# A change to a kernel

A Trainium2 kernel in Tile. Each change is traced through the code before it is run; then its result is given, and at the end why.

## The inputs

From the reference program:

~~~python
D_MODEL = 1024
BATCH = 1
SEQ = 512
DEPTH = 2
CHUNK = 64
Q_BLOCK = 128
PLE_DIM = 256
RMS_EPS = 1e-6
SB_HEADS = 8
SB_HEAD_DIM = 64
SB_WIDTH = SB_HEADS * SB_HEAD_DIM
DA_HEADS = 4
DA_HEAD_DIM = 64
DA_V_DIM = 2 * DA_HEAD_DIM
DA_QK_WIDTH = DA_HEADS * 2 * DA_HEAD_DIM
DA_WIDTH = DA_HEADS * DA_V_DIM
ROPE_THETA = 500000.0
ROPE_DIM = DA_HEAD_DIM // 4
N_GROUPS = 4
EXPERTS_PER_GROUP = 8
N_EXPERTS = N_GROUPS * EXPERTS_PER_GROUP
TOP_K = 2
EXPERT_HIDDEN = 256
MOE_BLOCK = 256
IN_SIZES = (SB_WIDTH, SB_WIDTH, SB_WIDTH, DA_QK_WIDTH, DA_QK_WIDTH, DA_WIDTH, D_MODEL, D_MODEL)
IN_WIDTH = sum(IN_SIZES)
IN_OFFSETS = tuple(int(o) for o in np.cumsum(IN_SIZES)[:-1])
DEPTH_2 = 1
EPS = 1e-6
D_FF = 2816
MLA_HEADS = 8
MLA_Q_RANK = 384
MLA_KV_RANK = 256
MLA_NOPE = 64
MLA_ROPE = 32
MLA_V = 64
MLA_THETA = 10000.0
MLA_WIDTH = MLA_HEADS * MLA_V
DIL_HEADS = 8
DIL_HEAD_DIM = 64
DIL_PATTERNS = ((128, 1), (512, 4), (2048, 16))
DIL_WIDTH = DIL_HEADS * DIL_HEAD_DIM
def setup_inputs(seed=0):
    out = dict(first_inputs(seed))
    for name, value in second_inputs(seed + 1).items():
        if name != "x":
            out[name + "_2"] = value
    return out
def setup_inputs(seed=0):
    import zlib
    import numpy as np
    out = dict(_drawn_inputs(seed))
    spreads = {}
    factors = {'b_router_group': 3.806, 'g_ple': 4.359, 'q_norm_g_2': 6.069, 'ffn2_post_g_2': 3.583}
    for name, (base, spread) in spreads.items():
        noise = np.random.default_rng([zlib.crc32(name.encode()), seed]).standard_normal(out[name].shape)
        drawn = base * np.exp(spread * noise) if base else spread * noise
        out[name] = __import__('jax').numpy.asarray(drawn.astype(out[name].dtype))
    for name, factor in factors.items():
        out[name] = (out[name] * factor).astype(out[name].dtype)
    return out
~~~

## The kernel

This version passes the check below. Parts that the changes do not touch are left out, as marked.

~~~python
import math
from contextlib import ExitStack
from itertools import chain
import ml_dtypes
import numpy as np
import concourse.bass as bass
from concourse import mybir
F = mybir.dt.float32
R = mybir.dt.float32r
BF = mybir.dt.bfloat16
I32 = mybir.dt.int32
U32 = mybir.dt.uint32
# ... lines 13 to 15 left out
S = 512
NT = 4
D = 1024
KT = 8
DEPTH = 2
EPS = 1e-6
NE = 32
CAP = 64
ROUNDS = S // CAP
NRAW, NMORE = 3, 5
NSPLIT = 2
# ... lines 27 to 56 left out
    tiles = lambda a: a.reshape(NT, 128, S).transpose(1, 0, 2)
# ... lines 58 to 60 left out
def layouts(i):
# ... lines 62 to 67 left out
    vec, at = [], {}
    def col(name, v):
        c = _cols(v)
        at[name] = (sum(x.shape[1] for x in vec), c.shape[1])
# ... lines 72 to 85 left out
    wi, br, wo, pg, pw, wr, ex = [], [], [], [], [], [], []
    two = lambda t: t.reshape(-1, 2, 128, t.shape[2]).transpose(0, 2, 1, 3).reshape(-1, 128, 2 * t.shape[2])
    for l in range(DEPTH):
# ... lines 89 to 97 left out
        wi.append(two(t[o1]))
        a, b = _stat(i["w_br_a"][l], 4), _stat(i["w_br_b"][l], 4)
        br.append(two(_pair(a, b)))
        for dst, n in ((wo, "w_o"), (pg, "w_ple_gate")):
            t = _stat(i[n][l], KT)
            dst.append(two(t))
        pw.append(_stat(i["w_ple"][l], 2).transpose(1, 0, 2).reshape(128, 2048))
        wr.append(_mov(np.concatenate([i["w_router_group"][l], i["w_router_expert"][l]], axis=1), KT))
        gu = np.concatenate([i["w_exp_gate"][l].reshape(NE, KT, 128, 256), i["w_exp_up"][l].reshape(NE, KT, 128, 256)],
                            axis=3).transpose(0, 2, 1, 3).reshape(NE, 128, 4096)
        dn = i["w_exp_down"][l].reshape(NE, 2, 128, 1024).transpose(0, 2, 1, 3).reshape(NE, 128, 2048)
        ex.append(np.concatenate([gu, dn], axis=2).reshape(NE, 128, 3, 2048).transpose(0, 2, 1, 3))
    o["w_in"], o["w_br"] = f(np.stack(wi)), f(np.stack(br))
    o["w_o"], o["w_pg"], o["w_pw"], o["w_rt"], o["w_ex"] = (f(np.stack(v)) for v in (wo, pg, pw, wr, ex))
# ... lines 112 to 118 left out
    sw = np.concatenate([kr[:, 16:32], kr[:, 0:16]], axis=1)
    t = np.concatenate([ckv, kr, sw, np.zeros((D, 64), w.dtype), cq], axis=1)
# ... lines 121 to 126 left out
    uq = np.concatenate([uq, uq[:, :, 80:96], uq[:, :, 64:80]], axis=2).reshape(384, 1024)
    o["m_uq"] = f(_stat(uq, 3).reshape(2, 4, 128, 384).transpose(0, 2, 1, 3).reshape(2, 128, 1536))
    o["m_ukv"] = f(np.concatenate([_stat(i[n + "_2"][0], 2).transpose(1, 0, 2).reshape(128, 1024) for n in ("w_uk", "w_uv")],
                                  axis=1))
# ... lines 131 to 135 left out
def weave(*parts):
    live = [[g, n, 0] for g, n in parts]
    while live:
        w = min(live, key=lambda w: (w[2] + 0.5) / w[1])
        w[2] += 1
        if next(w[0], live) is live:
            live.remove(w)
class Pool:
    def __init__(self, pool, bufs):
        self.pool, self.bufs = pool, bufs
# ... lines 146 to 164 stand in the diff
        self.t += 1
        if square:
            self.square(t, x)
    def square(self, t, x):
        b, nc = self.b, self.b.nc
        if t == 0:
            self.sum = b.kp.tile([128, S], F, tag="ssq", name=b.name("ssq"), bufs=1)
            nc.scalar.activation(self.sum, x, AF.Square)
        else:
            sq = b.kp.tile([128, S], F, tag="ta", name=b.name("sq"), bufs=2)
            nc.scalar.activation(sq, x, AF.Square)
            if t == KT - 1:
                self.sums = [self.sum, sq]
            else:
                nc.vector.tensor_add(self.sum, self.sum, sq)
    def rstd(self):
        return self.b.rstd(self.sums, D)
class Store:
    def __init__(self, b, out):
        self.b, self.out, self.t = b, out, 0
    def square(self, t, x):
        pass
    def tile(self, x, square=True, quick=False):
        self.b.nc.sync.dma_start(self.out[:, self.t], x)
        self.t += 1
class Build:
    def __init__(self, tc, I, at, taps=None):
        self.tc, self.nc, self.I, self.at, self.taps = tc, tc.nc, I, at, taps
        self.ctx = ExitStack()
        self.uid = 0
        self.cp = self.ctx.enter_context(tc.tile_pool(name="const", bufs=1))
        self.pp = self.ctx.enter_context(tc.tile_pool(name="psum", bufs=1, space=bass.MemoryType.PSUM))
        self.used = [0] * 8
        self.banks(acc=2, s=3, t=3)
        self.dp = self.ctx.enter_context(tc.tile_pool(name="dram", bufs=1, space=bass.MemoryType.DRAM))
        self.xp = self.ctx.enter_context(tc.tile_pool(name="acts", bufs=1))
        self.wp = self.ctx.enter_context(tc.tile_pool(name="weights", bufs=1))
        self.kp = self.ctx.enter_context(tc.tile_pool(name="work", bufs=1))
        self.more, self.turn = None, 0
        self.wide = False
        self.first, self.pieces = None, {}
        self.set_users, self.set_load = [], None
    def name(self, s):
        self.uid += 1
        return f"{s}_{self.uid}"
    def table(self, which):
# ... lines 211 to 213 left out
        if self.set_load is not None and not self.set_users:
# ... lines 215 to 228 left out
    def pool(self, ctx, name, side="left", **bufs):
        return Pool(ctx.enter_context(self.tc.tile_pool(name=self.name(name), bufs=1, side=side, reuse_waits="tile")), bufs)
    def xtile(self, name="x"):
        return self.xp.tile([128, S], F, tag="x", name=self.name(name), bufs=KT)
    def pair(self, name="xs"):
        return (self.xp.tile([128, S], R, tag="xh", name=self.name(name + "h"), bufs=KT),
                self.xp.tile([128, S], R, tag="xl", name=self.name(name + "l"), bufs=KT))
# ... lines 236 to 242 left out
    def ps(self, tag):
        bank = min(self.rings[tag], key=lambda i: self.used[i])
        self.used[bank] = max(self.used) + 1
        return self.pp.tile([128, 512], F, tag=f"bank{bank}", name=self.name(tag), bufs=1)
    def load(self, ap, ring=None):
        if self.first is not None:
            t, self.first = self.first, None
            return t
        if ring is None and self.more is not None:
            self.turn = (self.turn + 1) % (NRAW + NMORE)
        if ring == "more" or (ring is None and self.more is not None and self.turn >= NRAW):
            t = self.more.tile([128, 2048], F, tag="more", name=self.name("more"), bufs=NMORE)
        else:
            t = self.wp.tile([128, 2048], F, tag="raw", name=self.name("raw"), bufs=NRAW)
# ... lines 257 to 259 left out
    def split(self, raw, c0, n, lo_eng=None):
        hi = self.wp.tile([128, 1024], R, tag="whi", name=self.name("whi"), bufs=NSPLIT)
        lo = self.wp.tile([128, 1024], R, tag="wlo", name=self.name("wlo"), bufs=NSPLIT)
        src = raw[:, c0:c0 + n]
        self.nc.scalar.copy(hi[:, :n], src)
        (lo_eng or self.nc.vector).tensor_sub(lo[:, :n], src, hi[:, :n].bitcast(F))
        return hi, lo
    def split512(self, t):
        return [w[:, :512] for w in self.split(t, 0, 512)]
    def parts(self, src, hi, lo, hi_eng=None, lo_eng=None):
        if (hi_eng or self.nc.scalar) is self.nc.scalar:
            self.nc.scalar.copy(hi, src)
        else:
            hi_eng.tensor_copy(hi, src)
        (lo_eng or self.nc.vector).tensor_sub(lo, src, hi.bitcast(F))
    def mm3(self, out, wh, wl, xh, xl, first, last):
        mm = self.nc.tensor.matmul
        mm(out, wh, xh, start=first, stop=False)
        mm(out, wh, xl, start=False, stop=False)
        mm(out, wl, xh, start=False, stop=last)
    def constants(self):
        nc, cp = self.nc, self.cp
        T = lambda shape, dt, name: cp.tile(shape, dt, name=name)
        def ld(name, dt=F, once=False):
            ap = self.I[name]
            t = T(list(ap.shape), dt, "in_" + name) if not once else self.kp.tile([128, 512], F, tag="ta", name=name, bufs=2)
            t = t[:, :ap.shape[1]]
            (nc.scalar if name == "vec" else nc.sync).dma_start(t, ap)
            return t
        self.vec = ld("vec")
        k = ld("k32")
        self.ident, self.swap, self.fold, self.slots = k[:, 0:128], k[:, 128:256], k[:, 256:320], k[:, 320:320 + CAP]
        kb = ld("kbf", BF)
        self.identb, self.notbefore, self.later = kb[:, 0:128], kb[:, 128:256], kb[:, 256:384]
        self.cst, self.brt = ld("cst"), ld("brt")
        tri = ld("tri", once=True)
# ... lines 296 to 303 stand in the diff
        nc.gpsimd.tensor_copy(self.onesr, self.ones)
        nc.gpsimd.tensor_scalar(self.negones, self.ones, -1.0, None, op0=ALU.mult)
        self.lam, self.tabs = [], {}
    def lambdas(self):
        nc = self.nc
        lam = self.kp.tile([128, 512], F, tag="ta", name="lam", bufs=2)
        nc.sync.dma_start(lam, self.I["lam"])
        for l in range(DEPTH):
# ... lines 312 to 315 left out
            nc.vector.tensor_reduce(sm, pr, axis=AX.X, op=ALU.add)
# ... lines 317 to 320 left out
            nc.vector.tensor_scalar(lm[:, 1:2], lm[:, 0:1], init, -1.0, op0=ALU.add, op1=ALU.mult)
            self.lam.append(lm[:, 1:2])
    def angles(self, name, pos, inv, sign, rows, tile):
        nc = self.nc
        ang, ps = tile(F), tile(I32)
        nc.sync.dma_start(ps, self.I[pos])
        nc.vector.tensor_copy(ang, ps)
        col = lambda c: self.cst[:, c:c + 1]
        nc.vector.tensor_scalar(ang, ang, col(inv), None, op0=ALU.mult)
        co, si = tile(F), ps.bitcast(F)
        self.trig(ang, co, si, tile(F), tile(F))
        nc.vector.tensor_scalar(si, si, col(sign), None, op0=ALU.mult)
        if rows is not None:
            nc.vector.tensor_scalar(co, co, col(rows), col(rows + 1), op0=ALU.mult, op1=ALU.add)
# ... lines 335 to 342 left out
    def trig(self, ang, co, si, k, r):
# ... lines 344 to 346 left out
        nc.vector.tensor_scalar(k, k, magic, None, op0=ALU.add)
        nc.vector.tensor_scalar(k, k, -magic, None, op0=ALU.add)
        c1 = 6.28125
        c2 = float(np.float32(np.round((2 * math.pi - c1) * 2.0 ** 21) / 2.0 ** 21))
        c3 = float(np.float32(2 * math.pi - c1 - c2))
        nc.vector.scalar_tensor_tensor(r, k, -c1, ang, op0=ALU.mult, op1=ALU.add)
# ... lines 353 to 371 left out
        V = nc.vector
# ... lines 373 to 379 left out
        V.scalar_tensor_tensor(y, a, 5.0, y, op0=ALU.add, op1=ALU.mult)
# ... lines 381 to 397 left out
        nc.scalar.activation(out, pb, AF.Copy, scale=scale)
        return out
    def dense(self, acc, raw, c0, kt, xs, k0=0, first=True, last=True):
        done = 0
        while done < kt:
            n = min(kt - done, 8)
            wh, wl = self.pieces.pop((id(raw), c0), None) or self.split(raw, c0 + done * 128, n * 128)
            for j in range(n):
                k = done + j
                xh, xl = xs[k0 + k]
                s = slice(j * 128, (j + 1) * 128)
                self.mm3(acc, wh[:, s], wl[:, s], xh, xl, first and k == 0, last and k == kt - 1)
            done += n
# ... lines 411 to 418 left out
        raw = pool.tile([128, 512], F, tag="tsp", name=self.name("raw2"), bufs=2)
# ... lines 420 to 434 left out
    def roped(self, acc, scale, rb, tab, pool, tag):
        nc = self.nc
        T = lambda t: pool.tile([128, 512], F, tag=t, name=self.name(t), bufs=3)
        f, c = T("tsp"), T("ta")
        nc.vector.scalar_tensor_tensor(f, acc, scale, rb, op0=ALU.mult, op1=ALU.mult)
# ... lines 440 to 445 left out
    def both(self, f, pool, tag):
        hi = pool.tile([128, 512], R, tag=tag + "h", name=self.name(tag + "h"), bufs=4)
        lo = pool.tile([128, 512], R, tag=tag + "l", name=self.name(tag + "l"), bufs=4)
        self.parts(f, hi, lo, lo_eng=self.nc.gpsimd)
        return hi, lo
    def sticks(self, q, k, vs, m, pool, y):
        nc = self.nc
        mm = nc.tensor.matmul
# ... lines 454 to 456 left out
        rows = [slice(64 * h, 64 * h + 64) for h in heads]
        sps = {}
        for kts in ((3, 2), (1,), (0,)):
# ... lines 460 to 472 left out
            for h, z in enumerate(zs):
                ta = pool.tile([128, 512], F, tag="ta", name=self.name("ta"), bufs=2)[:, :w]
# ... lines 475 to 500 left out
    def differential(self, q, k, vs, lam, gs, pool, y):
        nc = self.nc
        mm = nc.tensor.matmul
        (qh, ql), (kh, kl) = q, k
        at = [pool.tile([128, 512], F, tag="u", name=self.name("at"), bufs=12) for _ in range(NT)]
# ... lines 506 to 520 left out
            st = pool.tile([128, 3, len(qts), 2], F, tag=f"dst{len(qts)}", name=self.name("dst"), bufs=2)
            es = []
            for j, s in enumerate(ss):
                e = pool.tile([128, 512], F, tag="ta", name=self.name("ta"), bufs=2)
# ... lines 525 to 547 left out
        of = pool.tile([128, 512], F, tag="tw", name=self.name("tw"), bufs=2)
        nc.scalar.copy(of, o)
        sq = pool.tile([128, 512], F, tag="ta", name=self.name("ta"), bufs=2)
# ... lines 551 to 553 left out
        nc.vector.scalar_tensor_tensor(y, of, gs, rb, op0=ALU.mult, op1=ALU.mult)
    def merge(self, ya, yb, back, pool, gates, branches, tile_of, rb, bias=None):
# ... lines 556 to 559 left out
        for src in (ya, yb):
            for m in range(4):
                hi = yp.tile([128, S], R, tag="yh", name=self.name("yh"), bufs=8)
                lo = yp.tile([128, S], R, tag="yl", name=self.name("yl"), bufs=8)
# ... lines 564 to 571 left out
        for m in range(KT):
# ... lines 573 to 584 left out
            hi = pool.tile([128, S], R, tag="mgh", name=self.name("mgh"), bufs=KT)
            lo = pool.tile([128, S], R, tag="mgl", name=self.name("mgl"), bufs=KT)
# ... lines 587 to 590 left out
    def mixer1(self, l, pre, back):
        nc, tc = self.nc, self.tc
        with ExitStack() as c0:
          with ExitStack() as c:
            pool = self.pool(c, "mix", ta=3, tsp=3, tw=3, **{f"sp{i}{k}": 2 for i in "hl" for k in range(3)})
            W = self.I["w_in"][l]
            xs = pre.xs
# ... lines 598 to 604 left out
            def values(c0, vs):
                vs += [U() for _ in range(NT)]
                for m in range(4):
# ... lines 608 to 610 left out
                    for t in range(NT):
                        nc.scalar.activation(vs[t][:, m * 128:(m + 1) * 128], pt[:, t * 128:(t + 1) * 128], AF.Copy,
                                             scale=r[:, t:t + 1])
# ... lines 614 to 627 left out
            def queries(m):
                raw = self.load(W[2 + m])
                qk = qks[m] = []
                for i, sc in enumerate((0.125, 1.0)):
# ... lines 632 to 634 left out
                    qk.append(self.both(f, pool, "qk"))
# ... lines 636 to 639 left out
                raw = self.load(W[6 + m])
                qk = qk2s[m] = []
                for i, sc in enumerate((0.125, 1.0)):
                    qk.append(self.roped(tile_of(raw, i), sc, rb, tab, pool, "rk"))
# ... lines 644 to 646 left out
            for m in range(4):
                ms = slice(m * 128, (m + 1) * 128)
                parts = [(self.sticks(*qks[m], va, m, pool, ya[m]), 3)]
                parts.append((self.differential(*qk2s[m], [v[:, ms] for v in vb], self.lam[l], gs, pool, yb[m]), 3))
                if m < 3:
                    parts.append((queries(m + 1), 4))
                weave(*parts)
          self.banks(acc=2, s=3, t=3)
          with ExitStack() as c:
            pool = self.pool(c, "br")
            x, merged = self.merge(ya, yb, back, pool, lambda m: self.load(W[12 + m]), lambda m: self.load(self.I["w_br"][l, m]),
                                   tile_of, rb)
            nxt = self.before_experts(l)
            for m in range(KT):
                if m % 2 == 0:
                    raw = self.load(self.I["w_o"][l, m // 2])
                acc = self.acc()
                self.dense(acc, raw, (m % 2) * 1024, KT, merged)
                nc.vector.tensor_add(x[m], acc, x[m])
                nxt.tile(x[m])
            self.wide = False
        return x, nxt
    def before_experts(self, l):
        nc = self.nc
        V = nc.vector
        self.ct, self.ce = ExitStack(), ExitStack()
        tok = self.pool(self.ct, "tok", "right")
        early = self.pool(self.ce, "early", "right")
        B = lambda shape, dt, tag, bufs=1: early.tile(shape, dt, tag=tag, name=self.name(tag), bufs=bufs)
        wf = B([128, KT, 36], F, "wf")
        nc.sync.dma_start(wf.rearrange("p k n -> p (k n)"), self.I["w_rt"][l])
        wr = B([128, KT, 128], R, "wr")
        nc.gpsimd.memset(wr.bitcast(F), 0.0)
        V.tensor_copy(wr[:, :, 0:36], wf)
        V.tensor_sub(wr[:, :, 36:72], wf, wr[:, :, 0:36].bitcast(F))
        fold36 = B([128, 36], F, "fold36")
# ... lines 683 to 689 stand in the diff
            self.turn = NRAW - 1
            with ExitStack() as c2:
                gates, rows = self.experts(l, pre, c2)
            emb = self.embed(l, c)
            pre = Ahead(self, f"g_ple{l}")
            self.combine(x, gates, rows, pre)
            self.ple(l, x, emb, pre, nxt)
            self.more = None
        return x
    def experts(self, l, pre, c):
        nc, tc = self.nc, self.tc
        mm = nc.tensor.matmul
        V = nc.vector
        W = self.I["w_ex"]
        pool = self.pool(c, "plan")
        P = lambda shape, dt, tag, bufs=1: pool.tile(shape, dt, tag=tag, name=self.name(tag), bufs=bufs)
        gates = self.kp.tile([128, 2, NT], F, tag="gates", name=self.name("gates"), bufs=1)
        wr, fold36 = self.router
        xs = pre.xs
        with ExitStack() as c2:
            ET = mybir.EngineType
            c2.enter_context(tc.manual_schedule(engines={ET.PE, ET.Activation}))
            late = self.pool(c2, "late")
            T = lambda shape, dt, tag, bufs=1: late.tile(shape, dt, tag=tag, name=self.name(tag), bufs=bufs)
            ahead = [self.load(W[l, i // 3, i % 3], "more" if i < NMORE else "raw") for i in range(NMORE + NRAW)]
            pl = self.ps("acc")
            def router(k):
# ... lines 717 to 731 stand in the diff
            lf = T([128, S], F, "lf")
            nc.scalar.copy(lf, pl)
# ... lines 734 to 741 stand in the diff
            V.tensor_tensor(L, L, self.brt[:, None, l * 36:(l + 1) * 36].to_broadcast([128, NT, 36]), op=ALU.add)
            G, E = L[:, :, 0:4], L[:, :, 4:36]
            ramp = T([128, 36], F, "ramp")
            nc.gpsimd.iota(ramp[:, 0:4], pattern=[[-1, 4]], base=4, channel_multiplier=0, allow_small_or_imprecise_dtypes=True)
            nc.gpsimd.iota(ramp[:, 4:36], pattern=[[-1, 32]], base=32, channel_multiplier=0,
                           allow_small_or_imprecise_dtypes=True)
            st = T([128, 8, NT], F, "st")
            cur = lambda a, n: a[:, :, None].to_broadcast([128, NT, n])
            row = lambda a: a[:, None, :].to_broadcast([128, NT, a.shape[-1]])
            def first(src, n, ra, mx, tag):
                V.tensor_reduce(mx, src, axis=AX.X, op=ALU.max)
                o = T([128, NT, n], F, tag)
                V.tensor_tensor(o, src, cur(mx, n), op=ALU.is_equal)
                V.tensor_mul(o, o, row(ra))
                V.tensor_reduce(st[:, 7], o, axis=AX.X, op=ALU.max)
# ... lines 757 to 760 left out
            V.tensor_scalar(sg, sg, -NEGBIG, NEGBIG, op0=ALU.mult, op1=ALU.add)
            em = T([128, NT, 32], F, "em")
            V.tensor_tensor(em.rearrange("p t (g e) -> p t g e", g=4), E.rearrange("p t (g e) -> p t g e", g=4),
                            sg[:, :, :, None].to_broadcast([128, NT, 4, 8]), op=ALU.add)
            s1 = first(em, 32, ramp[:, 4:36], st[:, 2], "s1")
            em2 = T([128, NT, 32], F, "em2")
            V.scalar_tensor_tensor(em2, s1, 3 * NEGBIG, em, op0=ALU.mult, op1=ALU.add)
            s2 = first(em2, 32, ramp[:, 4:36], st[:, 3], "s2")
            ar = T([128, NT, 32], R, "ar")
            V.tensor_add(ar, s1, s2)
            a = ar.bitcast(F)
            pr = self.ps("t")
            flat = lambda v: v.rearrange("p t e -> p (t e)")
            mm(pr[:, 0:128], self.before, flat(ar), start=True, stop=False, skip_group_check=True)
            for j in range(NT - 1):
                n = NT - 1 - j
                mm(pr[:, (j + 1) * 32:128].rearrange("p (t e) -> p t e", e=32), self.onesr,
                   ar[:, j:j + 1, :].to_broadcast([128, n, 32]), start=False, stop=False, skip_group_check=True)
            for j in range(NT):
                mm(pr[:, 128:160], self.onesr, ar[:, j], start=False, stop=(j == NT - 1), skip_group_check=True)
            rank = P([128, NT, 32], F, "rank")
            V.scalar_tensor_tensor(flat(rank), pr[:, 0:128], 1.0, flat(a), op0=ALU.add, op1=ALU.mult)
            most = P([128, 1], F, "most")
            V.tensor_reduce(most, pr[:, 128:160], axis=AX.X, op=ALU.max)
            over = P([128, 1], I32, "over")
            V.tensor_copy(over, most)
            base = T([128, NT], F, "base")
            nc.gpsimd.iota(base, pattern=[[-256, NT]], base=4096, channel_multiplier=-2, allow_small_or_imprecise_dtypes=True)
            V.tensor_tensor(em, a, cur(base, 32), op=ALU.mult)
            dest = P([128, NT, 32], R, "dest")
            V.tensor_sub(dest, em, s2)
            ge = T([128, NT, 4], F, "ge")
            V.tensor_tensor(ge, G, cur(st[:, 0], 4), op=ALU.subtract)
            self.act(ge, ge, AF.Exp)
            V.tensor_reduce(st[:, 1], ge, axis=AX.X, op=ALU.add)
            V.tensor_sub(st[:, 4], st[:, 3], st[:, 2])
            self.act(st[:, 4], st[:, 4], AF.Exp)
            V.scalar_tensor_tensor(st[:, 5], st[:, 4], 1.0, st[:, 1], op0=ALU.add, op1=ALU.mult)
            V.reciprocal(gates[:, 0], st[:, 5])
            V.tensor_mul(gates[:, 1], gates[:, 0], st[:, 4])
            rr = P([128, NT, 2], R, "rr")
            V.tensor_copy(rr[:, :, 0], r)
            V.tensor_sub(rr[:, :, 1], r, rr[:, :, 0].bitcast(F))
        self.ce.close()
        rows = self.dp.tile([2 * S, D], F, name=self.name("rows"))
# ... lines 806 to 821 stand in the diff
                    pg = self.ps("t")
                    ks = slice(k * 128, (k + 1) * 128)
                    for i, hx in enumerate(self.rows):
                        for t in range(NT):
                            mm(pg[:, i * w:(i + 1) * w], hx[:, t, ks], oh[:, t].rearrange("p e s -> p (e s)"),
                               start=(i == 0 and t == 0), stop=(i == 1 and t == NT - 1), skip_group_check=True)
                    src = pg[:, 0:2 * w].rearrange("p (i e s) -> p e i s", i=2, e=n)
                    dst = xe[k].rearrange("p e (i s) -> p e i s", i=2)
                    if k % 2:
                        V.tensor_copy(dst, src)
                    else:
                        nc.scalar.copy(dst, src)
                    if k == 0:
                        pr = self.ps("t")
                        for i in range(2):
                            for t in range(NT):
                                mm(pr[:, 0:n * CAP], rr[:, t, i:i + 1].to_broadcast([128, 128]), oh[:, t].rearrange("p e s -> p (e s)"),
                                   start=(i + t == 0), stop=(i == 1 and t == NT - 1))
                        nc.scalar.copy(rs.rearrange("p e s -> p (e s)"), pr[:, 0:n * CAP])
                    yield
            return oh, xe, rs, steps()
        def hidden(xe, weights, out):
            acc = self.ps("acc")
            for k in range(KT):
                wh, wl = weights(k)
                mm(acc, xe(k), wh, start=(k == 0), stop=False)
                mm(acc, xe(k), wl, start=False, stop=(k == KT - 1))
                if k % 2:
                    yield
            gu = P([128, 512], F, "gu", 2)
            nc.scalar.copy(gu, acc)
            out.append(gu)
        def result(gu, rs, weights, y, act):
            pf = self.ps("t")
            for j in range(4):
                mm(pf[:, j * CAP:(j + 1) * CAP], gu[:, j * 128:(j + 1) * 128], self.fold, start=True, stop=True)
            hid = P([128, 4, CAP], F, "hid", 2)
            V.tensor_tensor(hid, pf[:, 0:4 * CAP].rearrange("p (j s) -> p j s", j=4), rs[:, None, :].to_broadcast([128, 4, CAP]),
                            op=ALU.mult)
            act(hid[:, 0:2], hid[:, 0:2], AF.Silu)
            V.tensor_mul(hid[:, 0:2], hid[:, 0:2], hid[:, 2:4])
            yield
            ps = self.ps("s")
            for j in range(2):
                ws = [weights(j, i) for i in range(2)]
                for i in range(2):
                    mm(ps[i * CAP:(i + 1) * CAP], hid[:, j], ws[i], start=(j == 0), stop=(j == 1), skip_group_check=True)
            yield
            nc.scalar.copy(y[:, 0:512], ps[0:CAP])
            V.tensor_copy(y[:, 512:1024], ps[CAP:2 * CAP])
        def places(oh, i, col, n):
            pi = self.ps("t")
            for t in range(NT):
                mm(pi[:, 0:2], oh[:, t, i:i + 2].rearrange("p e s -> p (e s)"), col(t), start=(t == 0), stop=(t == NT - 1))
            idx = P([128, 1], I32, "idx", 3)
            for j in range(n):
                ss = slice(j * CAP, (j + 1) * CAP)
                V.tensor_scalar(idx[ss], pi[ss, j:j + 1], -1.0, 4096.0, op0=ALU.mult, op1=ALU.add)
            return idx
        def scatter(y, idx):
            n = y.shape[0]
            s = nc.gpsimd.indirect_dma_start(out=rows, out_offset=bass.IndirectOffsetOnAxis(ap=idx[0:n, :1], axis=0),
                                             in_=y, in_offset=None, bounds_check=2 * S - 1, oob_is_err=False)
# ... lines 885 to 894 stand in the diff
            if n % 2 == 0:
                raws[e, n // 2] = chunk(e, n // 2)
                if n == 2:
                    raws[e, 2] = chunk(e, 2)
            parts[e, n] = self.split(raws[e, n // 2], n % 2 * 1024, 1024)
        with tc.manual_schedule(engines={ET.PE, ET.Activation, ET.DVE}):
            out, back = [], iter(())
# ... lines 902 to 912 stand in the diff
                    y = P([128, D], F, "y", 2)
                front = hidden(lambda k: xe[k][:, i], lambda k: [w[:, k % 2 * 512:k % 2 * 512 + 512] for w in parts[e, k // 2]], out)
                split(e, 2)
                next(front)
                next(front)
                step()
                split(e, 3)
                for _ in back:
                    pass
                if done and e % 2 == 0:
                    scatter(*done)
                next(front)
                if e + 1 < NE:
                    split(e + 1, 0)
                for _ in front:
                    pass
                if e + 1 < NE:
                    split(e + 1, 1)
                step()
                back = result(out.pop(), rs[:, i], lambda j, i, e=e: raws[e, 2][:, j * 1024 + i * 512:j * 1024 + i * 512 + 512],
                              y[i % 2 * CAP:i % 2 * CAP + CAP], self.act)
                next(back)
# ... lines 935 to 970 stand in the diff
        nc = self.nc
        mm = nc.tensor.matmul
        with ExitStack() as c:
            pool = self.pool(c, "comb")
            dg = pool.tile([128, NT, 2, 128], F, tag="dgg", name=self.name("dgg"))
            for t in range(NT):
                for i in range(2):
                    nc.vector.tensor_scalar(dg[:, t, i], self.ident, gates[:, i, t:t + 1], None, op0=ALU.mult)
            for t in range(NT):
                yt = pool.tile([128, 2, D], F, tag="yt", name=self.name("yt"), bufs=3)
                nc.sync.dma_start(yt, rows[t * 256:(t + 1) * 256].rearrange("(p k) d -> p k d", k=2))
                for half in range(2):
                    pt = self.ps("s")
                    for j in range(4):
                        k = half * 4 + j
                        for i in range(2):
                            mm(pt[:, j * 128:(j + 1) * 128], yt[:, i, k * 128:(k + 1) * 128], dg[:, t, i],
# ... lines 988 to 991 left out
                    if t == NT - 1:
                        for j in range(4):
                            nxt.tile(x[half * 4 + j])
    def kept(self):
        return self.dp.tile([128, KT, S], F, name=self.name("back"))
    def sigmoid_of(self, acc, rb, pool, bias=None):
        g = pool.tile([128, S], F, tag="tg", name=self.name("tg"), bufs=4)
        self.nc.vector.tensor_mul(g, acc, rb)
        if bias is None:
            self.act(g, g, AF.Sigmoid)
# ... lines 1002 to 1023 stand in the diff
        self.ahead = [self.load(self.I["w_pg"][l, m]) for m in range(4)]
        return emb
    def ple(self, l, x, emb, pre, nxt):
        nc = self.nc
        with ExitStack() as c:
            pool = self.pool(c, "ple")
            rb = self.spread(pre.rstd())
            self.table("sigmoid_and_others")
            self.wide = True
            for m in range(KT):
                acc = self.acc()
                self.dense(acc, self.ahead[m // 2], (m % 2) * 1024, KT, pre.xs)
                g = self.sigmoid_of(acc, rb, pool)
                nc.vector.tensor_mul(g, g, emb[m])
                nc.vector.tensor_add(x[m], x[m], g)
                nxt.tile(x[m])
            self.wide = False
    def final_norm(self, x, pre, nxt):
        rb = self.spread(pre.rstd())
        g = self.g("g_final")
        for t in range(KT):
            self.nc.vector.scalar_tensor_tensor(x[t], x[t], g[:, t:t + 1], rb, op0=ALU.mult, op1=ALU.mult)
            nxt.tile(x[t])
    def post_norm(self, x, f, pre, gname, half, nxt):
        nc = self.nc
        rb = self.spread(pre.rstd(), scale=0.5 if half else 1.0)
        g = self.g(gname)
        for t in range(KT):
            nc.vector.scalar_tensor_tensor(f[t], f[t], g[:, t:t + 1], rb, op0=ALU.mult, op1=ALU.mult)
            (nc.gpsimd if t % 2 == 0 and t else nc.vector).tensor_add(x[t], x[t], f[t])
            nxt.tile(x[t], False, t < 2)
        for t in range(KT):
            nxt.square(t, x[t])
    def ffn(self, x, n, pre, nxt):
        nc = self.nc
        V = nc.vector
        NH = 22
        with ExitStack() as c:
            pool = self.pool(c, "ffn")
            xs = pre.xs
            rb = self.spread(pre.rstd())
# ... lines 1065 to 1067 left out
            for m in range(NH):
                raw = self.load(self.I[n + "_gu"][m])
                ag, au = self.acc(), self.acc()
                if m == 0:
                    self.both_dense((ag, au), raw, xs)
# ... lines 1073 to 1075 left out
                a = self.kp.tile([128, S], F, tag="ta", name=self.name("a"), bufs=2)
# ... lines 1077 to 1080 left out
                hi = pool.tile([128, S], R, tag="hh", name=self.name("hh"), bufs=NH)
                lo = pool.tile([128, S], R, tag="hl", name=self.name("hl"), bufs=NH)
# ... lines 1083 to 1099 left out
    def softmax_pair(self, q, k, rows, vs, m, scale, pool, y, cnt=None, neg=None):
        nc = self.nc
        V = nc.vector
        mm = nc.tensor.matmul
        T = lambda shape, tag, bufs: pool.tile(shape, F, tag=tag, name=self.name(tag), bufs=bufs)
# ... lines 1105 to 1146 left out
    def mixer2(self, pre, back, nxt):
        nc, tc = self.nc, self.tc
        V = nc.vector
        with ExitStack() as c0:
          xs = pre.xs
          with ExitStack() as c:
# ... lines 1153 to 1156 left out
            T = lambda shape, dt, tag, bufs: pool.tile(shape, dt, tag=tag, name=self.name(tag), bufs=bufs)
            M = lambda shape, dt, tag, bufs: mla.tile(shape, dt, tag=tag, name=self.name(tag), bufs=bufs)
# ... lines 1159 to 1167 left out
            for m in range(6):
# ... lines 1169 to 1176 left out
                if m != 2:
# ... lines 1178 to 1187 left out
                    hi, lo = (M([128, S], R, "cs", 6) if m > 2 else self.xp.tile([128, S], R, tag="x", name=self.name("cs"), bufs=KT)
# ... lines 1189 to 1210 left out
            def store(pt, rc, vst, m):
                for t in range(NT):
                    dst, src = vst[t][:, m * 128:(m + 1) * 128], pt[:, t * 128:(t + 1) * 128]
# ... lines 1214 to 1225 left out
            def split96(f, A=T):
                hi, lo = A([128, S], R, "qkh", 4), A([128, S], R, "qkl", 4)
# ... lines 1228 to 1261 left out
            M = lambda shape, dt, tag, bufs: dil.tile(shape, dt, tag=tag, name=self.name(tag), bufs=bufs)
# ... lines 1263 to 1288 left out
            for m in range(4):
                parts = [heads2(m)]
# ... lines 1291 to 1311 left out
def program(tc, I, O, at, taps=None, stop=None):
    b = Build(tc, I, at, taps)
    nc = tc.nc
    with b.ctx:
# ... lines 1316 to 1325 left out
        back = I["xT"]
        def begin(pre):
            for t in range(KT):
                pre.tile(x[t], False)
# ... lines 1330 to 1332 left out
        def second(x, pre):
            back = b.kept()
            nxt = Ahead(b, "mix_pre_g", back)
            b.ffn(x, "ffn1", pre, nxt)
            pre = Ahead(b, "ffn2_pre_g")
            x = b.mixer2(nxt, back, pre)
            b.ffn(x, "ffn2", pre, Store(b, O["out"]))
        if stop is None:
            pre = begin(Ahead(b, "g_mix0"))
            for l in range(DEPTH):
                x, pre = b.mixer1(l, pre, back)
                back = b.kept() if l + 1 < DEPTH else None
                nxt = Ahead(b, f"g_mix{l + 1}", back) if l + 1 < DEPTH else Ahead(b)
                b.moe(l, x, pre, nxt)
                pre = nxt
            nxt = Ahead(b, "ffn1_pre_g")
            b.final_norm(x, pre, nxt)
            second(x, nxt)
        elif stop == "mix":
            x, _ = b.mixer1(0, begin(Ahead(b, "g_mix0")), back)
# ... lines 1353 to 1360 left out
def kernel(**inputs):
# ... lines 1362 to 1364 left out
    lay, at = layouts({k: np.asarray(v) for k, v in inputs.items()})
    nc = bacc.Bacc("TRN2", target_bir_lowering=False, num_devices=1)
    I = {k: nc.dram_tensor(f"in_{k}_dram", v.shape, mybir.dt.from_np(v.dtype), kind="ExternalInput").ap()
# ... lines 1368 to 1374 left out
~~~

## The check

Each version is built for the chip and then run in the instruction-level simulator with its race detector on. The run must end, and the outputs must be finite and agree with the reference within bounds. A version can fail by a data race, a semaphore race, a deadlock, NaN or inf, wrong values, a read of memory that it has not written, or a refusal by the build. The simulator fills memory that was never written with NaN and refuses most reads of bytes that still belong to an earlier tile. Tile gives a tile its slot at its first write; tiles of one tag take their slots in the order in which the code first writes them, while other ready work may be reordered; a deadlock over slots is found when the kernel is built.

## Change 1, to the kernel above

~~~diff
--- before.py
+++ after.py
@@ -146,19 +146,25 @@
     def tile(self, shape, dt, tag, name, bufs=1):
         return self.pool.tile(shape, dt, tag=tag, name=name, bufs=self.bufs.get(tag, bufs))
 class Ahead:
-    def __init__(self, b, gain=None, back=None):
-        self.b, self.gain, self.back = b, gain, back
-        self.xs, self.t = [], 0
+    def __init__(self, b, gain=None, back=None, keep=None):
+        self.b, self.gain, self.back, self.keep = b, gain, back, keep
+        self.xs, self.xg, self.t = [], [], 0
     def tile(self, x, square=True, quick=False):
         b, nc, t = self.b, self.b.nc, self.t
         if self.gain is not None:
             g = b.g(self.gain)[:, t:t + 1]
             hi, lo = b.pair()
-            if quick:
-                nc.vector.tensor_scalar(hi, x, g, None, op0=ALU.mult)
+            if self.keep is not None:
+                f = self.keep.tile([128, S], F, tag="xg", name=b.name("xg"), bufs=KT)
+                nc.vector.tensor_scalar(f, x, g, None, op0=ALU.mult)
+                b.parts(f, hi, lo)
+                self.xg.append(f)
             else:
-                nc.scalar.activation(hi, x, AF.Copy, scale=g)
-            nc.vector.scalar_tensor_tensor(lo, x, g, hi.bitcast(F), op0=ALU.mult, op1=ALU.subtract)
+                if quick:
+                    nc.vector.tensor_scalar(hi, x, g, None, op0=ALU.mult)
+                else:
+                    nc.scalar.activation(hi, x, AF.Copy, scale=g)
+                nc.vector.scalar_tensor_tensor(lo, x, g, hi.bitcast(F), op0=ALU.mult, op1=ALU.subtract)
             self.xs.append((hi, lo))
         if self.back is not None:
             nc.sync.dma_start(self.back[:, t], x)
@@ -296,8 +302,6 @@
         self.ones = T([128, 128], F, "ones")
         nc.gpsimd.memset(self.ones, 1.0)
         self.negtri, self.before = T([128, 128], R, "negtri"), T([128, 128], R, "before")
-        self.identr = T([128, 128], R, "identr")
-        nc.gpsimd.tensor_copy(self.identr, self.ident)
         self.negones, self.onesr = T([128, 128], R, "negones"), T([128, 128], R, "onesr")
         nc.gpsimd.tensor_copy(self.negtri, tri[:, 0:128])
         nc.gpsimd.tensor_copy(self.before, tri[:, 128:256])
@@ -683,7 +687,7 @@
         V.tensor_add(fold36, self.ident[:, 0:36], self.ident[:, 36:72])
         self.router = wr, fold36
         self.rows = [tok.tile([128, NT, D], R, tag=tag, name=self.name(tag)) for tag in ("hth", "htl")]
-        return Ahead(self, f"g_ffn{l}")
+        return Ahead(self, f"g_ffn{l}", keep=early)
     def moe(self, l, x, pre, nxt):
         with ExitStack() as c:
             self.more = self.pool(c, "more")
@@ -717,15 +721,14 @@
                 mm(pl, wr[:, k], xs[k][0], start=(k == 0), stop=False)
                 mm(pl, wr[:, k], xs[k][1], start=False, stop=(k == KT - 1))
             def to_rows(k):
-                for part, dst in zip(xs[k], self.rows):
-                    pk = self.ps("s")
-                    for t in range(NT):
-                        ts = slice(t * 128, (t + 1) * 128)
-                        mm(pk[:, ts], part[:, ts], self.identr, start=True, stop=True)
-                    nc.scalar.copy(dst[:, :, k * 128:(k + 1) * 128], pk.rearrange("p (t f) -> p t f", f=128))
+                pk = self.ps("s")
+                for t in range(NT):
+                    ts = slice(t * 128, (t + 1) * 128)
+                    nc.tensor.transpose(pk[:, ts], pre.xg[k][:, ts], self.ident)
+                self.parts(pk.rearrange("p (t f) -> p t f", f=128), *(w[:, :, k * 128:(k + 1) * 128] for w in self.rows))
             for k in range(KT - 1):
                 router(k)
-            for k in range(2):
+            for k in range(KT - 1):
                 to_rows(k)
             r = pre.rstd()
             router(KT - 1)
@@ -734,8 +737,7 @@
             pt = self.ps("t")
             for t in range(NT):
                 mm(pt[:, t * 36:(t + 1) * 36], lf[0:72, t * 128:(t + 1) * 128], fold36[0:72], start=True, stop=True)
-            for k in range(2, KT):
-                to_rows(k)
+            to_rows(KT - 1)
             L = T([128, NT, 36], F, "L")
             V.tensor_tensor(L, pt[:, 0:NT * 36].rearrange("p (t e) -> p t e", t=NT), r[:, :, None].to_broadcast([128, NT, 36]),
                             op=ALU.mult)
@@ -806,16 +808,17 @@
         ep = self.pool(c, "exp")
         P = lambda shape, dt, tag, bufs=1: ep.tile(shape, dt, tag=tag, name=self.name(tag), bufs=bufs)
         self.table("silu_and_others")
+        GR = 4
         scat = []
         tags = ["xh", "xl"]
         def gather(n, rk):
-            oh = P([128, NT, n, CAP], R, "oh", 2)
+            oh = P([128, NT, GR, CAP], R, "oh", 2)[:, :, :n]
             for t in range(NT):
                 V.tensor_tensor(oh[:, t], self.slots[:, None, :].to_broadcast([128, n, CAP]),
                                 rk[:, t, :, None].to_broadcast([128, n, CAP]), op=ALU.is_equal)
             tags.reverse()
-            xe = [self.xp.tile([128, n, 128], R, tag=tags[0], name=self.name("xe"), bufs=KT) for k in range(KT)]
-            rs = P([128, n, CAP], F, "rs", 2)
+            xe = [self.xp.tile([128, GR, 128], R, tag=tags[0], name=self.name("xe"), bufs=KT)[:, :n] for k in range(KT)]
+            rs = P([128, GR, CAP], F, "rs", 2)[:, :n]
             def steps():
                 w = n * CAP
                 for k in range(KT):
@@ -885,10 +888,41 @@
             for o in scat:
                 tc.declare_no_dep(s.ins, o.ins, reason="each slot has a row of its own")
             scat.append(s)
-        GR = 4
-        nxt = gather(GR, rank[:, :, 0:GR])
+        groups = [range(0, 2)] + [range(e, min(e + GR, NE)) for e in range(2, NE, GR)]
+        take = lambda g: gather(len(g), rank[:, :, g.start:g.stop])
+        nxt = take(groups[0])
         for _ in nxt[3]:
             pass
+        v = nc.values_load(over[0:1, 0:1], min_val=0, max_val=S)
+        with tc.If(v > CAP):
+            rk2 = P([128, NT, NE], F, "rk2")
+            rc, dc = P([128, NT, 2], F, "rc"), P([128, NT, 2], R, "dc")
+            nc.gpsimd.memset(rc, -1.0)
+            V.tensor_copy(rk2, rank)
+            with tc.For_i(1, ROUNDS, 1) as rnd:
+                V.tensor_scalar(rk2, rk2, float(-CAP), None, op0=ALU.add)
+                with tc.If(v > rnd * CAP):
+                    with tc.For_i(0, NE, 1) as e:
+                        V.tensor_copy(rc[:, :, 0:1], rk2[:, :, bass.ds(e, 1)])
+                        V.tensor_copy(dc, dest[:, :, bass.ds(e, 1)].bitcast(F).to_broadcast([128, NT, 2]))
+                        oh, xe, rs, steps = gather(2, rc)
+                        for _ in steps:
+                            pass
+                        idx = places(oh, 0, lambda t: dc[:, t], 1)
+                        y = P([128, D], F, "y", 2)
+                        def piece(q, i):
+                            t = self.kp.tile([128, S], F, tag="ta", name=self.name("piece"), bufs=2)
+                            nc.sync.dma_start(t, W[l, bass.ds(e, 1), q, :, i * 512:i * 512 + 512].rearrange("o p n -> (o p) n"))
+                            return t
+                        out = []
+                        for _ in hidden(lambda k: xe[k][:, 0], lambda k: self.split512(piece(k // 4, k % 4)), out):
+                            pass
+                        for _ in result(out[0], rs[:, 0], lambda j, i: piece(2, 2 * j + i), y[0:CAP],
+                                        nc.scalar.activation):
+                            pass
+                        nc.gpsimd.indirect_dma_start(
+                            out=rows, out_offset=bass.IndirectOffsetOnAxis(ap=idx[0:CAP, :1], axis=0),
+                            in_=y[0:CAP], in_offset=None, bounds_check=2 * S - 1, oob_is_err=False)
         chunk = lambda e, q: ahead.pop(0) if ahead else self.load(W[l, e, q])
         raws, parts = {}, {}
         def split(e, n):
@@ -902,11 +936,17 @@
             split(0, 0)
             split(0, 1)
             for e in range(NE):
-                i = e % GR
+                g = next(g for g in groups if e in g)
+                i = e - g.start
                 if i == 0:
                     oh, xe, rs, _ = nxt
-                    nxt = gather(GR, rank[:, :, e + GR:e + 2 * GR]) if e + GR < NE else None
-                step = lambda: nxt and next(nxt[3])
+                    n = groups.index(g) + 1
+                    nxt = take(groups[n]) if n < len(groups) else None
+                    if nxt is None:
+                        self.embedding(l, tags[1])
+                def step():
+                    for _ in range(KT // len(g) // 2 if nxt else 0):
+                        next(nxt[3])
                 if e % 2 == 0:
                     done = (y, idx) if e else None
                     idx = places(oh, i, lambda t: dest[:, t, e:e + 2], 2)
@@ -935,36 +975,6 @@
             for _ in back:
                 pass
             scatter(y, idx)
-        v = nc.values_load(over[0:1, 0:1], min_val=0, max_val=S)
-        with tc.If(v > CAP):
-            rk2 = P([128, NT, NE], F, "rk2")
-            rc, dc = P([128, NT, 2], F, "rc"), P([128, NT, 2], R, "dc")
-            nc.gpsimd.memset(rc, -1.0)
-            V.tensor_copy(rk2, rank)
-            with tc.For_i(1, ROUNDS, 1) as rnd:
-                V.tensor_scalar(rk2, rk2, float(-CAP), None, op0=ALU.add)
-                with tc.If(v > rnd * CAP):
-                    with tc.For_i(0, NE, 1) as e:
-                        V.tensor_copy(rc[:, :, 0:1], rk2[:, :, bass.ds(e, 1)])
-                        V.tensor_copy(dc, dest[:, :, bass.ds(e, 1)].bitcast(F).to_broadcast([128, NT, 2]))
-                        oh, xe, rs, steps = gather(2, rc)
-                        for _ in steps:
-                            pass
-                        idx = places(oh, 0, lambda t: dc[:, t], 1)
-                        y = P([128, D], F, "y", 2)
-                        def piece(q, i):
-                            t = self.xp.tile([128, S], F, tag=tags[1], name=self.name("piece"), bufs=KT)
-                            nc.sync.dma_start(t, W[l, bass.ds(e, 1), q, :, i * 512:i * 512 + 512].rearrange("o p n -> (o p) n"))
-                            return t
-                        out = []
-                        for _ in hidden(lambda k: xe[k][:, 0], lambda k: self.split512(piece(k // 4, k % 4)), out):
-                            pass
-                        for _ in result(out[0], rs[:, 0], lambda j, i: piece(2, 2 * j + i), y[0:CAP],
-                                        nc.scalar.activation):
-                            pass
-                        nc.gpsimd.indirect_dma_start(
-                            out=rows, out_offset=bass.IndirectOffsetOnAxis(ap=idx[0:CAP, :1], axis=0),
-                            in_=y[0:CAP], in_offset=None, bounds_check=2 * S - 1, oob_is_err=False)
         self.ct.close()
         return gates, rows
     def combine(self, x, gates, rows, nxt):
@@ -1002,22 +1012,22 @@
         else:
             self.act(g, g, AF.Sigmoid, bias=bias)
         return g
+    def embedding(self, l, tag):
+        T = lambda dt: self.xp.tile([128, S], dt, tag=tag, name=self.name("pe"), bufs=KT)
+        self.emb = []
+        for t in range(2):
+            f, hi, lo = T(F), T(R), T(R)
+            self.nc.sync.dma_start(f, self.I["pT"][l, :, t])
+            self.parts(f, hi, lo)
+            self.emb.append((hi, lo))
     def embed(self, l, c):
         nc = self.nc
-        pool = self.pool(c, "emb")
+        pool = self.pool(c, "emb", "right")
         pw = self.load(self.I["w_pw"][l])
-        ps = []
-        for t in range(2):
-            pf = pool.tile([128, S], F, tag="pf", name=self.name("pf"), bufs=2)
-            nc.sync.dma_start(pf, self.I["pT"][l, :, t])
-            hi = pool.tile([128, S], R, tag="ph", name=self.name("ph"), bufs=2)
-            lo = pool.tile([128, S], R, tag="pl", name=self.name("pl"), bufs=2)
-            self.parts(pf, hi, lo)
-            ps.append((hi, lo))
         emb = []
         for m in range(KT):
             acc = self.acc()
-            self.dense(acc, pw, m * 256, 2, ps)
+            self.dense(acc, pw, m * 256, 2, self.emb)
             e = pool.tile([128, S], F, tag="emb", name=self.name("emb"), bufs=KT)
             nc.scalar.copy(e, acc)
             emb.append(e)
~~~

### Trace

1. The hunks in order.
   - `Ahead`: new `keep` pool and list `xg`. A kept tile `f` has tag "xg", [128, 512] F, `bufs=KT`, and `parts(f, hi, lo)` makes the pair.
   - `constants`: `identr` goes.
   - `before_experts`: passes `keep=early`.
   - `to_rows`: one transpose set per k from `pre.xg[k]` with `self.ident` into an "s" bank, then `parts` into hth/htl. The calls are regrouped as k = 0..6, then 7.
   - `gather`: `oh`, `xe` and `rs` are allocated at GR = 4 and sliced to n. Tags are "oh" (2), "xh"/"xl" (8) and "rs" (2).
   - Groups become 2, 4, 4, ..., 2. The overflow block (`values_load`, `If`, `For_i`) moves ahead of the expert loop, and `piece` uses kp tag "ta" (2).
   - Expert loop: group lookup, `step` runs several gather steps, and `embedding(l, tags[1])` runs at the last group.
   - The old overflow block goes.
   - `embed`: the right-side pool keeps only the "emb" tiles, and the inputs come from `self.emb`.

2. `Ahead` with `keep`. Does the low part keep its meaning? `f = x*g` is rounded to F, hi is a copy of f, and `tensor_sub(lo, src, hi.bitcast(F))` gives the remainder of f. All operands are in SBUF and are written before they are read. `xg` has 8 tiles for 8 slots. They are last read in `to_rows(KT - 1)`, traced before `self.ce.close()`. This hunk closes. Space grows by 8 x 2048 = 16384 bytes per partition while early is open; the total cannot be formed from the printed lines.

3. `identr`. Its only printed reader was `mm(pk[:, ts], part[:, ts], self.identr, ...)`, which is replaced. Left-out lines cannot be checked.

4. `to_rows`. The transpose takes F data and an F identity into an F PSUM tile: four 128-column blocks, 512 columns, one bank. The Trainium skill's PSUM page lets transposes write the input dtype, and 4-byte elements avoid its pairing trouble. Next, `parts` copies PSUM to hth on ScalarE, then VectorE subtracts hth from PSUM into htl, which is one PSUM input and legal. Both read the same bank on different engines, but the subtraction needs hi and therefore follows the copy. The destination is [128, 4, 128] and the source is rearranged to the same shape. It splits the same f as hi/lo, so the values hold.

5. `gather` shapes. `oh` is [128, NT, 4, 64] sliced `[:, :, :n]`. With n = 2 the slice `oh[:, t].rearrange("p e s -> p (e s)")` is contiguous over 128 elements. `xe` is [128, n, 128] after slicing, and `dst` splits the last dim into i and s. The PSUM width is 2w = 256 for n = 2 and 512 for n = 4. Fine.

6. Groups. `range(0,2)`, then `range(2,6)` through `range(26,30)`, then `range(30,32)`. With group length 2, `KT // 2 // 2` = 2 gather steps per `step()`, two calls per expert and two experts: 8. With length 4 it is 1 x 2 x 4 = 8. So each successor's 8 copies finish within the current group.

7. The moved overflow block, inputs first. `over`, `rank` and `dest` were written in the plan section above. `places`, `hidden` and `result` are defined before it. `piece` tiles use "ta" with two slots: `hidden` consumes each through `split512` before the next is needed, and `result` holds two per j. The overflow's scatter targets rows of its own, and it carries no `declare_no_dep` against the main scatters. No fault appears here.

8. The moved block also calls `gather(2, rc)`, which executes `tags.reverse()` at trace time. Does the alternation of slots survive? Start: `tags = ["xh", "xl"]`.
   - `nxt = take(groups[0])`: reverse gives ["xl", "xh"], so the 8 `xe` tiles of group 0 are in "xl". `for _ in nxt[3]: pass` writes all 8.
   - Overflow gather: the `For_i` bodies are traced once as context managers, so there is one reverse, to ["xh", "xl"]. Its 8 `xe` tiles are in "xh".
   - At e = 0, `nxt = take(groups[1])`: reverse gives ["xl", "xh"], so group 1's `xe` tiles are also in "xl".
   
   Groups 0 and 1 therefore share a tag with `bufs=KT` = 8, all 8 slots held by group 0. Formerly the overflow gather came after every group, so its reverse separated no pair of adjacent groups.

9. Can group 0's slots be released in time? Run e = 0, i = 0. `front` is `hidden(lambda k: xe[k][:, i], ...)`. `next(front)` twice covers k = 0..3 for expert 0. Then `step()` runs two gather steps of group 1. In k = 0, PE writes `pg`, then `nc.scalar.copy(dst, src)` is the first write of group 1's `xe[0]` and needs an "xl" slot. Every group 0 tile is read again at e = 1 as `xe[k][:, 1]`, including `xe[0]`, so none can be released before expert 1's matmuls. The closure also still reads k = 4..7 for expert 0.

10. Can expert 1's matmuls run past that copy? The loop is under `tc.manual_schedule(engines={ET.PE, ET.Activation, ET.DVE})`, so those engines keep code order. On ScalarE the blocked copy stands ahead of `split(e, 3)`, whose `self.nc.scalar.copy(hi[:, :n], src)` makes the weights for k = 6, 7 of expert 0, and ahead of `split(e + 1, 0)` and `split(e + 1, 1)`, which make expert 1's weights. Expert 1's `hidden` on PE needs those splits. Thus the copy waits for a group 0 slot, the slot waits for expert 1's matmuls, the matmuls wait for splits, and the splits stand behind the copy. The cycle closes whether or not the `If` is taken at run time, since tags and slots are fixed while tracing.

11. Could another pool or slot break the cycle? The overflow's "xh" tiles are free after the block, but a tile of tag "xl" draws only from its own 8 slots. "oh" and "rs" have two slots each: group 0 keeps one, and overflow then group 1 use the other in turn, so they do not stall.

12. Remaining places. From group 1 on, the alternation is regular. At the last group `tags[1]` is the tag of the group before, and `embedding` takes 6 of its 8 slots: f, hi, lo twice, written before `embed` reads them. The right-side "emb" pool opens after `self.ct.close()`. None of this comes ahead of step 10.

13. Weighing. The 16 KiB growth of step 2 is an undecided possibility of a refusal. The cycle of steps 8 to 10 is certain on every schedule: the first write of group 1's `xe[0]` at e = 0 can never get a slot. The forecast is a deadlock over slots of tag "xl", found when the kernel is built.

Verdict before the run: it deadlocks (chance of passing: 3 in 100).

### Result

The version deadlocked.

~~~text
DeadlockException: Deadlock detected!
Tile raw_978_4653 (needed by I-4654, InstDMACopy from kernel.py::264) is waiting for a slot of tag 'raw' of pool 'weights' (bufs=3); all of that tag's slots are held by raw_760_3688, raw_761_3690, raw_762_3692.
Tile xe_880_4253 (needed by I-4293, InstTensorCopy from kernel.py::836) is waiting for a slot of tag 'xl' of pool 'acts' (bufs=8); all of that tag's slots are held by xe_799_3875, xe_800_3876, xe_801_3877, xe_802_3878, xe_803_3879, xe_804_3880, xe_805_3881, xe_806_3882.
Tile more_948_4532 (needed by I-4533, InstDMACopy from kernel.py::264) is waiting for a slot of tag 'more' of pool 'more_751' (bufs=5); all of that tag's slots are held by more_756_3680, more_757_3682, more_758_3684, more_759_3686, more_939_4479.
If the tiles on a line above must be live at the same time, raise bufs= for their tag or give some of them another tag.
  line 1380, in kernel: with tile.TileContext(nc) as tc:
~~~

## Trying a fix

Steps 8 to 10 found it: `xe_880` is group 1's first tile, waiting in `V.tensor_copy` or `nc.scalar.copy` on "xl", held by group 0's `xe_799` to `xe_806`. The "raw" and "more" lines follow from it. A second flip after the overflow block restores the alternation.

~~~diff
--- before.py
+++ after.py
@@ -924,4 +924,5 @@
                             out=rows, out_offset=bass.IndirectOffsetOnAxis(ap=idx[0:CAP, :1], axis=0),
                             in_=y[0:CAP], in_offset=None, bounds_check=2 * S - 1, oob_is_err=False)
+        tags.reverse()
         chunk = lambda e, q: ahead.pop(0) if ahead else self.load(W[l, e, q])
         raws, parts = {}, {}
~~~

Group 0 stays in "xl"; group 1 now takes "xh", whose overflow tiles have had their last use. The nine groups alternate, ending in "xl", so `embedding` takes six of eight "xh" slots after group 7's last matmul. No tile or byte is added. What remains is a fault hidden later in the schedule: the moved block's loops, the earlier `embedding`, or the right-side "emb" pool. None shows in the printed lines, so a pass is likely. Chance of passing: 86 in 100.

The patched version passed the check.

The patched version passed, though it was not run on a chip. The deadlock is gone, and the "raw" and "more" waits went with it. The patch cures the fault and takes back no part of the change. Giving the overflow tiles `tags[1]` without a flip would lead to the same tags; that was not run. The hunks were not proven singly.

## Why change 1 failed

The rule is from the text of the check, the code and the message: a tile needs a free slot of its tag at its first write, and engines kept in code order cannot pass the blocked instruction. Before the change, `gather` was called for the overflow only after the last group, so its flip fell between no two groups whose tiles are live together.

On a chip. The build stops while the instructions are being ordered, so no program exists and nothing reaches a chip.

The trace in hindsight. The forecast was right, by the true cause. Step 8 decided it by counting the reversals; steps 9 and 10 closed the cycle. Step 3 rested on left-out lines for other readers of `identr`; the patched version builds and passes without it. Step 2 left the space total open with 16384 more bytes; the patched version keeps that growth and passes, so the space doubt is settled. Step 10 is right that it makes no difference whether the `If` is taken, but its reason is loose: only the tags are fixed while tracing, and the slots are given later, while the build orders the instructions.

To carry over. When calls of a helper with trace-time state, such as a tag toggle, are moved, added or removed, replay the state call by call and check that tiles live together still get different tags, or one tag with slots enough for all of them. An untaken `If` still advances that state.
